# A change to a kernel

A Trainium2 kernel in Tile. Each change is traced through the code before it is run; then its result is given, and at the end why.

## The inputs

From the reference program:

~~~python
D_MODEL = 1024
BATCH = 1
SEQ = 2048
DEPTH = 1
N_MIXERS = 4
EPS = 1e-6
CONV_WIDTH = 31
HGRN_EXPAND = 128
HGRN_HEADS = D_MODEL // HGRN_EXPAND
HGRN_CHUNK = 64
POOL_WINDOWS = (2, 4, 8, 16)
POOL_GROUPS = len(POOL_WINDOWS)
POOL_DIM = D_MODEL // POOL_GROUPS
SB_HEADS = 16
SB_HEAD_DIM = D_MODEL // SB_HEADS
SB_BLOCK = 128
MOE_GROUPS = 4
MOE_EXPERTS_PER_GROUP = 8
MOE_EXPERTS = MOE_GROUPS * MOE_EXPERTS_PER_GROUP
MOE_TOP_K = 2
MOE_HIDDEN = D_MODEL // 2
MOE_BLOCK = 128
kernel_name = "hybrid_interleaved_conv_hgrn2_pool_stickbreak_hmoe"
_drawn_inputs = setup_inputs
def setup_inputs(seed: int = 0) -> dict:
    key = jax.random.key(seed)
    ks = iter(jax.random.split(key, 40))
    def nrm(shape, scale):
        return jax.random.normal(next(ks), shape, jnp.float32) * scale
    D = D_MODEL
    NA, NB, NC, ND = (_n_layers_of(m) for m in range(N_MIXERS))
    inv = D ** -0.5
    E, F = MOE_EXPERTS, MOE_HIDDEN
    return {
        "x": nrm((BATCH, SEQ, D), 1.0),
        "c": nrm((BATCH, D), 1.0),
        "ada_w": nrm((DEPTH, D, 6 * D), 0.5 * inv),
        "ada_b": nrm((DEPTH, 6 * D), 0.02),
        "norm_mix_g": 1.0 + nrm((DEPTH, D), 0.05),
        "norm_ffn_g": 1.0 + nrm((DEPTH, D), 0.05),
        "final_g": 1.0 + nrm((D,), 0.05),
        "conv_w_in": nrm((NA, D, 2 * D), inv),
        "conv_b_in": nrm((NA, 2 * D), 0.02),
        "conv_w_dw": nrm((NA, CONV_WIDTH, D), CONV_WIDTH ** -0.5),
        "conv_b_dw": nrm((NA, D), 0.02),
        "conv_ln_g": 1.0 + nrm((NA, D), 0.05),
        "conv_ln_b": nrm((NA, D), 0.02),
        "conv_w_out": nrm((NA, D, D), inv),
        "hgrn_w_in": nrm((NB, D, 4 * D), inv),
        "hgrn_lb_logits": nrm((DEPTH, D), 0.5),
        "hgrn_norm_g": 1.0 + nrm((NB, D), 0.05),
        "hgrn_w_out": nrm((NB, D, D), inv),
        "pool_w": nrm((NC, POOL_GROUPS, POOL_DIM, POOL_DIM), POOL_DIM ** -0.5),
        "pool_b": nrm((NC, D), 0.02),
        "pool_scale": 1.0 + nrm((NC, D), 0.1),
        "sb_w_qkv": nrm((ND, D, 3 * D), inv),
        "sb_w_out": nrm((ND, D, D), inv),
        "moe_w_rg": nrm((DEPTH, D, MOE_GROUPS), inv),
        "moe_b_rg": nrm((DEPTH, MOE_GROUPS), 0.01),
        "moe_w_re": nrm((DEPTH, D, E), inv),
        "moe_b_re": nrm((DEPTH, E), 0.01),
        "moe_w_gate": nrm((DEPTH, E, D, F), inv),
        "moe_w_up": nrm((DEPTH, E, D, F), inv),
        "moe_w_down": nrm((DEPTH, E, F, D), F ** -0.5),
    }
def setup_inputs(seed=0):
    import zlib
    import numpy as np
    out = dict(_drawn_inputs(seed))
    spreads = {}
    factors = {'ada_b': 2.886,
     'norm_mix_g': 4.592,
     'norm_ffn_g': 3.051,
     'conv_b_in': 8.0,
     'conv_b_dw': 7.935,
     'conv_ln_g': 4.365,
     'conv_ln_b': 8.0,
     'moe_b_rg': 8.0,
     'moe_b_re': 8.0}
    for name, (base, spread) in spreads.items():
        noise = np.random.default_rng([zlib.crc32(name.encode()), seed]).standard_normal(out[name].shape)
        drawn = base * np.exp(spread * noise) if base else spread * noise
        out[name] = __import__('jax').numpy.asarray(drawn.astype(out[name].dtype))
    for name, factor in factors.items():
        out[name] = (out[name] * factor).astype(out[name].dtype)
    return out
~~~

## The kernel

This version passes the check below. Parts that the changes do not touch are left out, as marked.

~~~python
import math
from contextlib import ExitStack
import concourse.bass as bass
import concourse.tile as tile
from concourse import mybir
from concourse._compat import with_exitstack
from concourse.bass import ds
F32 = mybir.dt.float32
F16 = mybir.dt.float16
F32R = mybir.dt.float32r
BF16 = mybir.dt.bfloat16
I32 = mybir.dt.int32
U32 = mybir.dt.uint32
AF = mybir.ActivationFunctionType
OP = mybir.AluOpType
AX = mybir.AxisListType
PSUM = bass.MemoryType.PSUM
DRAM = bass.MemoryType.DRAM
P = 128
T = 2048
D = 1024
KD = D // P
F = 512
KF = F // P
E = 32
OUT_ROWS = T + P
G = 4
EG = 8
NT = T // P
CH = 512
N = [512, 512, 512, 512]
NCH = len(N)
NS = NCH * KD
PIECES = [(c, 0, n) for c, n in enumerate(N)]
PIECES[-1:] = [(len(N) - 1, h * N[-1] // 2, N[-1] // 2) for h in range(2)]
T0 = [sum(N[:c]) for c in range(NCH)]
TPC = [n // P for n in N]
W = 31
HALO = W - 1
EPS = 1e-6
PROFILE = ([(3, 32), (3, 0), (2, 64), (2, 32), (2, 0), (1, 64), (1, 64)] + [(1, 32)] * 6 + [(1, 0)] * 9
           + [(0, 64)] * 8 + [(0, 32)] * 2)
EARLY = 2
EREST = PROFILE[0][1]
NEARLY = EARLY * 128 + EREST
NRB = T // P
NOV = T * 2 // P + E
def order():
    small = [p for p in range(E) if not PROFILE[p][0]]
    large = [p for p in range(E) if PROFILE[p][0] and p != LATE]
    steps, ahead = [], AHEAD
    def add(p, b):
        nonlocal ahead
        steps.append((p, b))
        rows = 128 if b >= 0 else PROFILE[p][1]
        ahead += {128: 17.0, 64: 11.5, 32: 6.5}[rows] - 3.0
    while large or small:
        p = None
        if large and (ahead <= 0 or not small or 0 in large):
            p = large.pop(0 if ahead <= LARGE or 0 in large or len(large) < 2 else -1)
        elif small:
            add(small[0], -1)
            ahead -= 17.5
            small.pop(0)
            continue
        n, r = PROFILE[p]
        for b in ([-1] if r else []) + [*range(n)]:
            if b > 0 and (p or b >= EARLY):
                while small and ahead > 0:
                    add(small.pop(0), -1)
                    ahead -= 17.5
            add(p, b)
        ahead -= 17.5
        if not p:
            ahead = AHEAD
    return steps + [(LATE, b) for b in range(PROFILE[LATE][0])]
LATE = 1
assert PROFILE[LATE][1] == 0
AHEAD, LARGE = 0.0, -5.0
ORDER = order()
RAWB, HLB = 5, 12
FIRSTL = 1
LASTU = 600
MOE_URGENT = 600
TAPS = [[(0, 18)] * 3 + [(2, 13)] * 5, [(2, 14)] * KD, [(1, 16)] * KD, [(2, 14)] * 5 + [(4, 7)] * 3]
MAXQ = max(q for t in TAPS for q, _ in t)
RW = CH + 4 * (MAXQ - 1)
WPB, WRB, UPB = 8, 1, 4
TMPB = {"nT": 1, "yo": 1, "acc2": 2, "prod": 3}
BANKS = {"po": 1, "pa": 1, "pg": 1, "tr": 2, "lg": 1, "acc": 1, "out": 1}
LAG_DW, LAG_LN, LAG_OUT = 1, 2, 3
DELAY = 2
AFT = (3, 4)
FIRST_AFTER = 2
URGENT = 1500
COLS = {}
_n = 0
for _name, _w in (("c", KD), ("adab", 48), ("gm", KD), ("gf", KD), ("b_in", 16), ("b_dw", KD),
                  ("ln_g", KD), ("ln_b", KD), ("w_dw", KD * W), ("w_pe", KD * 4 * MAXQ), ("w_r", KD * 36), ("prof", 3)):
    COLS[_name] = (_n, _n + _w)
    _n += _w
NCOLS = _n
class Ring:
    def __init__(s, pool, name, n, *a):
        s.pools, s.next = [pool(f"{name}{i}", 1, *a) for i in range(n)], 0
    def tile(s, shape, dt, name):
        s.next += 1
        return s.pools[(s.next - 1) % len(s.pools)].tile(shape, dt, tag="t", name=name)
@with_exitstack
def moe_kernel(ctx, tc, x, cols, ada, fing, w_in, w_out, b_r, wgu, wd, out):
    nc = tc.nc
    V, S, Q = nc.vector, nc.scalar, nc.gpsimd
    const = ctx.enter_context(tc.tile_pool(name="const", bufs=1, reuse_waits="tile"))
    dram = ctx.enter_context(tc.tile_pool(name="dram", bufs=1, space=DRAM))
    x2acc = dram.tile([T + P, D], F32, name="x2acc")
    x1n_d = dram.tile([T, D], F32, name="x1n_d")
    wi_d = dram.tile([2, KD, 2, P, 4 * 256], F32, name="wi_d")
    wo_d = dram.tile([2, KD, P, D], F32, name="wo_d")
    g2_d = dram.tile([1, D], F32, name="g2_d")
    u_d = dram.tile([KD, P, HALO + T], F32, name="u_d")
    tab_d = dram.tile([E * P * NRB, 3], I32, name="tab_d")
    ov_d = dram.tile([NOV, 3], I32, name="ov_d")
    tabv = tab_d[:].rearrange("(e o b) c -> e o b c", o=P, b=NRB)
    p1 = ExitStack()
    def ct(shape, dt=F32, name=None):
        return const.tile(shape, dt, name=name)
# ... lines 127 to 129 left out
    def col(name):
        a, b = COLS[name]
        return colt[:, a:b]
# ... lines 133 to 178 left out
    def pool(name, bufs=1, stack=None, **kw):
        return (stack or p1).enter_context(tc.tile_pool(name=name, bufs=bufs, reuse_waits="tile", **kw))
# ... lines 181 to 192 left out
    zp = pool("zp", KD)
    right = ExitStack()
    wr = pool("wr", WRB, right, side="right")
    rp = pool("rp", 1, right, side="right")
    up = pool("up", UPB, right, side="right")
    last_bank = ExitStack()
    ps = {tag: pool("ps_" + tag, n, space=PSUM, **({"stack": last_bank, "side": "right"} if tag == "out" else {}))
          for tag, n in BANKS.items()}
    wr2 = c1.tile([P, KD, 64], F32, name="wr2")
    two = c1.tile([P, 36], F32, name="two")
    V.tensor_tensor(two[:], ident[:, :36], ident[:, 64:100], op=OP.add)
    halo = c0.tile([P, KD, HALO], F32, name="halo")
    V.memset(halo[:], 0.0)
    ent = c2.tile([P, NT, 2, 3], I32, name="ent")
    Q.iota(ent[:].rearrange("p i q c -> p i (q c)"), pattern=[[P, NT], [0, 6]], base=0, channel_multiplier=1)
    ini = c0.tile([P, NRB, 3], I32, name="ini")
    V.memset(ini[:].bitcast(F32), 0.0)
    Q.iota(ini[:, :, 1], pattern=[[0, NRB]], base=T, channel_multiplier=1)
    ebase = c2.tile([P, E], F32, name="ebase")
    V.tensor_scalar(ebase[:], iota_row[:, :E], float(P * NRB), None, op0=OP.mult)
    euler = c2.tile([P, 4 * (G + 1)], F32, name="euler")
    V.memset(euler[:], math.e)
    def urgent(offset=URGENT):
        return tc.high_priority(offset=offset)
    def group(name, slot):
        return grp[slot].tile([P, 4, D], F32, tag="grp", name=name)
    def bank(tag, name):
        return ps[tag].tile([P, 512], F32, tag=tag, name=name)
    def tmp(tag, name, shape=(P, 512), dt=F32):
        return sp[tag].tile(list(shape), dt, tag=tag, name=name)
    def raw(name, early):
        pool, tag = (zp, "zz") if early else (wr, name)
        return pool.tile([P, D], F32, tag=tag, name=name)
    def rsqrt(dst, src, n, scale, tag="ms"):
        m = sm.tile([P, 4], F32, tag=tag, name="ms")
        V.tensor_scalar(m[:, :n], src, scale, EPS, op0=OP.mult, op1=OP.add)
        Q.tensor_tensor(dst, m[:, :n], mhalf[:, :n], op=OP.pow)
    ca32 = c0.tile([P, KD, 32], F32, name="ca32")
    V.tensor_copy(ca32[:], ca[:, :, None].to_broadcast([P, KD, 32]))
    def mod_block(b, early, banks=("out", "out")):
        with urgent():
            if banks[0] == "po":
                r = wp.tile([P, D], F32, tag="w", name="adar")
            else:
                r = raw("adar", early)
            nc.sync.dma_start(r[:], ada[b])
            pb = bank(banks[0], "modps")
# ... lines 240 to 249 left out
    def prep_load(c):
        xs = group("xs", c == 1)
        t0 = T0[c] // P
        if c == 1:
            with tc.issue_after(u_stores[2].ins):
                nc.sync.dma_start(xs[:, :TPC[c], :], x[T0[c]:T0[c] + N[c], :].rearrange("(i p) d -> p i d", p=P))
        elif c == 0:
            for i in range(TPC[c]):
                nc.sync.dma_start(xs[:, i, :], x[(t0 + i) * P:(t0 + i + 1) * P, :])
        else:
            nc.sync.dma_start(xs[:, :TPC[c], :], x[T0[c]:T0[c] + N[c], :].rearrange("(i p) d -> p i d", p=P))
        return xs
    def prep_norm(c, xs):
        with urgent():
            ss = sm.tile([P, 4], F32, tag="ss", name="ss")
            rs = sm.tile([P, 4], F32, tag="rs", name="rs")
            for i in range(TPC[c]):
                junk = tmp("nT", "junk", (P, D), BF16)
                S.activation(junk[:], xs[:, i, :], AF.Square, accum_out=ss[:, i:i + 1])
            rsqrt(rs[:, :TPC[c]], ss[:, :TPC[c]], TPC[c], 1.0 / D)
            for i in range(TPC[c]):
                S.activation(xs[:, i, :], xs[:, i, :], AF.Copy, scale=rs[:, i:i + 1])
    def parts(a):
        return a.rearrange("p (i q) -> p i q", q=P)
    def split(v, h, l):
        S.activation(h, v, AF.Copy)
        V.tensor_tensor(l, v, h.bitcast(F32), op=OP.subtract)
    def prep_tr(c, xs, k):
        with urgent():
            n = N[c]
            pb = bank("tr", "xT")
            for i in range(TPC[c]):
                nc.tensor.transpose(pb[:, i * P:(i + 1) * P], xs[:, i, k * P:(k + 1) * P], ident[:])
            h = hp[f"hh{k}"].tile([P, CH], F32R, name="hh", tag="h")
            l = hp[f"hl{k}"].tile([P, CH], F32R, name="hl", tag="h")
            v = xs[:, :TPC[c], k * P:(k + 1) * P]
            S.activation(v, parts(pb[:, :n]), AF.Identity, bias=modc[:, k:k + 1], scale=A1[:, k:k + 1])
            split(v, parts(h[:, :n]), parts(l[:, :n]))
            hT[k] = (h, l)
    def w_unit(c, src, dst, priority=1500):
        with urgent(priority):
            h = wp.tile([P, D], F32R, tag="w", name="wh")
            l = wp.tile([P, D], F32R, tag="w", name="wl")
            if c == 0:
                r = raw("wraw", src.tensor.name == w_in.tensor.name)
                nc.sync.dma_start(r[:], src)
                S.activation(h[:], r[:], AF.Copy)
                V.tensor_tensor(l[:], r[:], h[:].bitcast(F32), op=OP.subtract)
# ... lines 298 to 303 left out
    def gemm(po, w, xx, n):
        for k in range(KD):
            xh, xl = xx[k]
            wh, wl = (w[m][:, k * P:(k + 1) * P] if len(w) == 2 else w[2 * m + k // 4][:, k % 4 * P:(k % 4 + 1) * P]
                      for m in range(2))
            nc.tensor.matmul(po[:, :n], wh, xh[:, :n], start=(k == 0), stop=False)
            nc.tensor.matmul(po[:, :n], wh, xl[:, :n], start=False, stop=False)
            nc.tensor.matmul(po[:, :n], wl, xh[:, :n], start=False, stop=(k == KD - 1))
    def w_last(j):
        if j < KD // 2:
            return w_unit(NCH - 1, None, (wo_d[0, j], wo_d[1, j]), 1)
        w = []
        for m, tag in enumerate(("hh", "hl")):
            for h in range(2):
                t = hp[f"{tag}{2 * j + h - KD}"].tile([P, CH], F32R, name="wlast", tag="h")
                nc.sync.dma_start(t[:].bitcast(F32), wo_d[m, j][:, h * 512:(h + 1) * 512])
                w.append(t)
        return w
    u_stores = {}
    def conv_in(c, j):
        n = N[c]
        u = up.tile([P, HALO + CH], F32, tag="u", name="u")
        uv = u[:, HALO:HALO + n]
        pg = bank("pg", "pg")
        gemm(pg, w_unit(c, w_in[j, 1], (wi_d[0, j, 1], wi_d[1, j, 1])), hT, n)
        with urgent():
            V.tensor_copy(u[:, :HALO], halo[:, j, :])
            S.activation(uv, pg[:, :n], AF.Tanh, bias=bh[:, 8 + j:9 + j], scale=0.5)
        pa = bank("pa", "pa")
        gemm(pa, w_unit(c, w_in[j, 0], (wi_d[0, j, 0], wi_d[1, j, 0])), hT, n)
# ... lines 334 to 340 left out
    d32 = sm.tile([P, 32], F32, tag="d32", name="d32", bufs=1)
# ... lines 342 to 347 left out
    def pe_taps(c, j, acc):
        n = N[c]
        nq = TAPS[c][j][0]
        rw = n + 4 * (nq - 1)
        if c * KD + j == NS - 1:
            last = group("R", 0)[:].rearrange("p i d -> p (i d)")
            R = last[:, 4 * (D - RW):].rearrange("p (g w) -> p g w", g=4)
            Wd = last[:, 4 * (D - RW) - 128 * MAXQ:4 * (D - RW)].rearrange("p (q c) -> p q c", c=32)
        else:
            R = rp.tile([P, 4, RW], F32, tag="R", name="R")
            Wd = wdp.tile(shw, F32, tag="Wd", name="Wd")
        wj = col("w_pe")[:, j * 4 * MAXQ:(j + 1) * 4 * MAXQ]
        with urgent():
            Q.tensor_tensor(Wd[:, :, :], d32[:, None, :].to_broadcast(shw), wj[:, :, None].to_broadcast(shw), op=OP.mult)
            for s in range(4):
                rows[c * KD + j] = nc.sync.dma_start(R[32 * s:32 * s + 32, :, :rw],
                                  u_d[j][:, T0[c] + s:T0[c] + s + rw].rearrange("(g c) w -> c g w", g=4))
        for q in range(nq):
            for g in range(4):
# ... lines 367 to 369 left out
    def dw(c, j, u):
# ... lines 371 to 373 left out
        if TAPS[c][j][0]:
            acc = bank("pg" if c * KD + j == NS - 1 else "acc", "acc")
            pe_taps(c, j, acc)
        t0 = 4 * TAPS[c][j][0]
# ... lines 378 to 389 left out
        y = yp.tile([P, 512], F32, tag="y", name="y")
# ... lines 391 to 400 left out
    def shared(c, kind, make):
        if (c, kind) not in kept:
            kept[c, kind] = make()
        return kept[c, kind]
    kept = {}
    def layer_norm(c, o, n, ys):
        with urgent():
            i0, ni = o // P, n // P
            mv = sm.tile([P, 4, 2], F32, tag="mv", name="mv")
            t = shared(c, "t", lambda: group("t", 0))
            for i in range(i0, i0 + ni):
                st = sm.tile([P, 2, 6], F32, tag="st", name="st")
# ... lines 413 to 421 left out
                rstd = sm.tile([P, 1], F32, tag="rstd", name="rstd")
                nmr = sm.tile([P, 1], F32, tag="nmr", name="nmr")
# ... lines 424 to 427 left out
            for k in range(KD):
# ... lines 429 to 431 left out
                zz = shared(c, f"z{k}", lambda: zp.tile([P, 2, CH], F32R, tag="zz", name="zz"))
                z[k] = (zz[:, 0, o:o + n], zz[:, 1, o:o + n])
                v = t[:, i0:i0 + ni, k * P:(k + 1) * P]
                S.activation(v, parts(pb[:, :n]), AF.Silu, bias=col("ln_b")[:, k:k + 1], scale=col("ln_g")[:, k:k + 1])
                split(v, *(parts(a) for a in z[k]))
            return z
    def conv_out_load(c, o, n):
        if (c, o, n) == PIECES[-2]:
            xr = xq.tile([P, n // P, D], F32, name="xr")[:]
        else:
            xr = group("xr", 1)[:, :n // P, :]
        for i in range(n // P):
            nc.sync.dma_start(xr[:, i, :], x[T0[c] + o + i * P:T0[c] + o + (i + 1) * P, :])
        return xr, bank("lg" if o == 0 else "acc", "lg")
    def conv_out(c, o, n, j, z, xr, lg):
# ... lines 447 to 450 left out
        with urgent():
# ... lines 452 to 457 left out
            V.tensor_tensor(xv, pb[:, :n].rearrange("p (i d) -> p i d", d=P), xv, op=OP.add)
            pb = bank("pg" if end else "out", "nT")
            for i in range(n // P):
                nc.tensor.transpose(pb[:, i * P:(i + 1) * P], xr[:, i, j * P:(j + 1) * P], ident[:])
# ... lines 462 to 466 left out
    def finish(c, o, n, xr, lg):
# ... lines 468 to 470 left out
        ss = sm.tile([P, 4], F32, tag="ss", name="ss2")
        rs = sm.tile([P, 4], F32, tag="rs", name="rs2")
# ... lines 473 to 479 left out
        L = sm.tile([P, 4, 36], F32, tag="L", name="L")
# ... lines 481 to 489 left out
    def router_bank(c, o):
        return "acc" if c == NCH - 2 else "tr" if (c, o) == PIECES[-2][:2] else "out"
    def first_max(dst, src, mx, n, w):
        shp = [P, n, w]
        V.tensor_tensor(dst, src, mx[:, :, None].to_broadcast(shp), op=OP.is_equal)
        V.tensor_tensor(dst, dst, desc[:, None, EG - w:].to_broadcast(shp), op=OP.mult)
        m = sm.tile([P, 4], F32, tag="fm", name="fm")
        V.tensor_reduce(m[:, :n], dst, axis=AX.X, op=OP.max)
        V.tensor_tensor(dst, dst, m[:, :n, None].to_broadcast(shp), op=OP.is_equal)
    def routing(c, o, nt, L):
        n = nt // P
        L = L[:, :n, :]
        def st(shape, name, dt=F32):
            return rt4.tile(shape, dt, name=name, tag=name) if n == 4 else sm.tile(shape, dt, tag=name + "2", name=name, bufs=1)
# ... lines 504 to 519 left out
        M = st([P, 2, n, E], "M", BF16)
# ... lines 521 to 527 left out
    def routing_end(c, o, n, L, st, vals, M, Ms):
# ... lines 529 to 531 left out
        for i in range(n):
            sl = slice(i * E, (i + 1) * E)
            nc.tensor.matmul(pk[:, sl], upper[:], Ms[:, i, :], start=True, stop=False)
            cp = sm.tile([P, E], BF16, tag="cp", name="cp")
# ... lines 536 to 563 left out
        for i in range(n):
            for q in range(2):
                d = Q.indirect_dma_start(out=tab_d[:, :], out_offset=bass.IndirectOffsetOnAxis(ap=hi[:, q, i:i + 1].bitcast(U32), axis=0),
                                         in_=ent[:, i0 + i, q, :], in_offset=None).ins
                end = len(writes) == 2 * n - 1
                for w in writes:
                    if end:
                        tc.add_manual_dep(d, w.name, sync, reason="all of the table's entries")
                    else:
                        tc.declare_no_dep(d, w.name, reason="other places of the table")
                if writes and not end:
                    tc.add_manual_dep(d, table_end[0].name, sync, reason="the table as it was")
# ... lines 576 to 578 left out
    def first_expert():
        with urgent():
            pc = bank("acc", "pcs")
            nc.tensor.matmul(pc[:, :E], ones_bf[:], Cpre[:], start=True, stop=True)
            k = sm.tile([P, 2, E], F32, tag="fk", name="fk", bufs=1)
            V.scalar_tensor_tensor(k[:, 0], pc[:, :E], float(E), iota_row[:, :E], op0=OP.mult, op1=OP.subtract)
            V.tensor_reduce(e0[:, 0:1], k[:, 0], axis=AX.X, op=OP.max)
            V.tensor_scalar(oh0[:], k[:, 0], e0[:, 0:1], None, op0=OP.is_equal)
            V.tensor_tensor(k[:, 1], oh0[:], iota_row[:, :E], op=OP.mult)
            V.tensor_reduce(e0[:, 1:2], k[:, 1], axis=AX.X, op=OP.add)
            V.tensor_copy(E0[:], e0[0:1, 1:2])
    def first_rows():
        with urgent():
            pc = bank("acc", "pcs")
            nc.tensor.matmul(pc[:, :E], ones_bf[:], Cpre[:], start=True, stop=True)
            k = sm.tile([P, 2, E], F32, tag="fk", name="fk", bufs=1)
            V.tensor_tensor(k[:, 0], oh0[:], pc[:, :E], op=OP.mult)
            V.tensor_reduce(e0[:, 0:1], k[:, 0], axis=AX.X, op=OP.add)
            d = sm.tile([P, 1 + EARLY], F32, tag="fd", name="fd", bufs=1)
# ... lines 598 to 602 left out
            ft = ep.tile([P, EARLY, 3], I32, name="fte")
            nc.sync.dma_start(ft[:], tabv[ds(e, 1), :, 0:EARLY, :].rearrange("e o b c -> (e o) b c"))
            rt = ep.tile([P, 3], I32, name="rte")
            small_rows(rt, e, EARLY, EREST)
            for b in range(-1, EARLY):
                m = P // EREST if b < 0 else 1
                t = rt if b < 0 else ft[:, b, :]
                xg = ep.tile([P, D // m], F32, name=f"xge{b + 1}")
# ... lines 611 to 617 left out
    def small_rows(rt, e, b, rest):
        m = P // rest
        for g in range(m):
            nc.sync.dma_start(rt[g * rest:(g + 1) * rest, :], tabv[ds(e, 1), 0:rest, b, :].rearrange("e o c -> (e o) c"))
        V.tensor_scalar(rt[:, 0:2], rt[:, 0:2], float(m), pgrp[m][:], op0=OP.mult, op1=OP.add)
    wrv = col("w_r").rearrange("p (k n) -> p k n", k=KD)
    def mod_A2():
        V.scalar_tensor_tensor(A2[:], modc[:, 32:40], 1.0, col("gf"), op0=OP.add, op1=OP.mult)
        V.memset(wr2[:], 0.0)
        V.tensor_tensor(wr2[:, :, :36], wrv, A2[:, :, None].to_broadcast([P, KD, 36]), op=OP.mult)
    def mod_end():
        pc = bank("out", "pc")
        row = sm.tile([1, 2, 36], F32, tag="brt", name="brt", bufs=1)
        nc.sync.dma_start(row[:, 0], b_r)
        for k in range(KD):
            nc.tensor.matmul(pc[:1, :36], modc[:, 24 + k:25 + k], wrv[:, k, :], start=(k == 0), stop=(k == KD - 1))
        V.tensor_tensor(row[:, 1], pc[:1, :36], row[:, 0], op=OP.add)
        pc = bank("out", "pcb")
        nc.tensor.matmul(pc[:, :36], ones_f[0:1, :], row[:, 1], start=True, stop=True)
        V.tensor_copy(cst[:], pc[:, :36])
    def mod_g2():
        pb = bank("out", "g2t")
        nc.tensor.transpose(pb[:KD, :P], modc[:, 40:48], ident[:])
        g2 = sm.tile([KD, P], F32, tag="g2r", name="g2r", bufs=1)
        V.tensor_copy(g2[:], pb[:KD, :P])
        nc.scalar.dma_start(g2_d[:].rearrange("o (k p) -> (o k) p", p=P), g2[:])
        zt = tmp("yo", "zt")
        V.memset(zt[:], 0.0)
        for h in range(2):
            nc.scalar.dma_start(x2acc[T:T + P, h * 512:(h + 1) * 512], zt[:])
            nc.scalar.dma_start(out[T:T + P, h * 512:(h + 1) * 512], zt[:])
# ... lines 649 to 657 left out
    mods = list(range(16, 24)) + list(range(32, 40)) + list(range(24, 32)) + list(range(40, 48))
    us, ys, zs, outs, ends = {}, {}, {}, {}, []
    done = 0
    def begin(piece):
        c, o, n = piece
        zs[piece] = layer_norm(c, o, n, [ys[c * KD + k] for k in range(KD)])
        outs[piece] = conv_out_load(c, o, n)
    def part(piece, j):
        conv_out(*piece, j, zs[piece], *outs[piece])
        if j == KD - 1:
            return routing(*piece, finish(*piece, *outs[piece]))
    for s in range(NS + LAG_OUT):
        c, j = divmod(s, KD)
        if s < NS:
            us[s] = conv_in(c, j)
            if c + 1 < NCH:
                if j == 4:
                    xs = prep_load(c + 1)
                    if c == 0:
                        with tc.issue_after(u_stores[4].ins):
                            table_end[0] = nc.sync.dma_start(tab_d[:].rearrange("(e o b) c -> o e (b c)", o=P, b=NRB),
                                              ini[:].rearrange("p b c -> p (b c)")[:, None, :].to_broadcast([P, E, NRB * 3])).ins
                if j == 5:
                    prep_norm(c + 1, xs)
# ... lines 682 to 691 left out
        if 1 <= co < NCH:
            ends.append((s + DELAY, part(PIECES[co - 1], jo)))
        while ends and (ends[0][0] <= s or s == NS + LAG_OUT - 1):
            f = ends.pop(0)[1]
            if f:
# ... lines 697 to 700 left out
        for _ in range(2 if s < KD else 1 if s >= LAG_OUT + KD - 1 else 0):
            if mods:
                mod_block(mods.pop(0), s < KD)
                if not mods:
                    mod_g2()
        if s == KD:
# ... lines 707 to 711 left out
    ep = ctx.enter_context(tc.tile_pool(name="ep", bufs=1, side="right", reuse_waits="tile"))
    xq = pool("xq", side="right")
    with tc.issue_after(rows[NS - 2].ins), tc.issue_after(rows[NS - 1].ins):
        wlast = [w_last(j) for j in range(KD)]
    g2t = {m: ep.tile([P, D // m], F32, name=f"g2t{m}") for m in (1, 2, 4)}
# ... lines 717 to 729 left out
    n_ovt = ct([1, 1], I32, name="n_ovt")
    p2 = ExitStack()
    tb = p2.enter_context(tc.tile_pool(name="tb", bufs=1, reuse_waits="tile"))
    def tt(shape, name, dt=F32):
        return tb.tile(shape, dt, name=name)
    used = [0]
    def pst(shape, name):
        used[0] += shape[1]
        return spare[:shape[0], used[0] - shape[1]:used[0]]
    io = iota_row[:E, :E]
    with tc.high_priority(offset=URGENT):
# ... lines 741 to 756 left out
        PM = tt([E, E], "PM")
# ... lines 758 to 777 left out
    po = pst([E, 1], "povs")
    nc.tensor.matmul(po, upper[:E, :E], novb[:], start=True, stop=True)
    V.tensor_copy(nov[:, 1:2], po)
    V.tensor_tensor(nov[:, 2:3], nov[:, 0:1], nov[:, 1:2], op=OP.add)
    ov = tt([E, 3 * NOV + 1], "ov")
    iv = iota_row[:E, :NOV]
    mk = tt([E, NOV], "mk")
    ib = tt([E, NOV], "ib")
    V.tensor_scalar(mk[:], iv, nov[:, 1:2], None, op0=OP.is_ge)
    V.scalar_tensor_tensor(mk[:], iv, nov[:, 2:3], mk[:], op0=OP.is_lt, op1=OP.mult)
    V.tensor_scalar(ov[:, :NOV], mk[:], ce[:, 1:2], None, op0=OP.mult)
    V.tensor_scalar(ib[:], iv, nov[:, 1:2], nfull, op0=OP.subtract, op1=OP.add)
    V.tensor_tensor(ov[:, NOV:2 * NOV], ib[:], mk[:], op=OP.mult)
    V.tensor_scalar(ib[:], iv, nov[:, 1:2], rest, op0=OP.is_equal, op1=OP.mult)
    V.tensor_tensor(ov[:, 2 * NOV:3 * NOV], ib[:], mk[:], op=OP.mult)
    V.tensor_copy(ov[:, 3 * NOV:], nov[:, 0:1])
    pv = pst([1, 3 * NOV + 1], "pov")
    nc.tensor.matmul(pv, ones_f[:, 0:1], ov[:], start=True, stop=True)
    ovi = tt([1, 3 * NOV], "ovi", I32)
    V.tensor_copy(ovi[:], pv[:, :3 * NOV])
    V.tensor_copy(n_ovt[:], pv[:, 3 * NOV:])
    Q.dma_start(ov_d[:].rearrange("(o n) c -> o c n", o=1), ovi[:].rearrange("p (c n) -> p c n", c=3),
                allow_slow_non_contiguous=True)
    p2.close()
    last_bank.close()
    p3 = ExitStack()
    xg = Ring(pool, "xg", 3, p3)
    xg.next = 1
    xr = pool("xr", 1, p3)
    xp = pool("xp", 2, p3)
    xt = pool("xt", 2, p3)
    rw = pool("rw", RAWB, p3)
    hl = [pool(f"wx{n}", 1, p3) for n in range(HLB)]
    ps_g = p3.enter_context(tc.tile_pool(name="ps_g", bufs=3, space=PSUM, reuse_waits="tile"))
    ps_x = p3.enter_context(tc.tile_pool(name="ps_x", bufs=3, space=PSUM, reuse_waits="tile"))
    ps_d = p3.enter_context(tc.tile_pool(name="ps_d", bufs=2, space=PSUM, reuse_waits="tile"))
    es, tix = {0: first}, {}
    loads, scattered = [], []
    def number(p):
        if p not in es:
            with tc.issue_after(loads[-1].ins):
                es[p] = nc.sync.value_load(Ei[0:1, p:p + 1], min_val=0, max_val=E - 1)
        return es[p]
    def load_table(p):
        nf, rest = PROFILE[p]
        ft = rt = None
        if nf:
            ft = xr.tile([P, 4, 3], I32, tag="ft", name="ft", bufs=4)
            if p:
                nc.sync.dma_start(ft[:, :nf, :], tabv[ds(number(p), 1), :, 0:nf, :].rearrange("e o b c -> (e o) b c"))
            else:
                for b in range(EARLY, nf):
                    for o, c, n in ((0, b, EREST), (P - EREST, b + 1, 0)):
                        nc.sync.dma_start(ft[o:o + (P - EREST if n else EREST), b, :],
                                          tabv[ds(number(p), 1), n:(P if n else EREST), c, :].rearrange("e o c -> (e o) c"))
        if p and rest:
            rt = xr.tile([P, 3], I32, tag="rt", name="rt", bufs=4)
            small_rows(rt, number(p), nf, rest)
        tix[p] = ft, rt
    def load_expert(p, tiles=range(6)):
        e = number(p)
        raws, parts = ws.setdefault(p, ([], []))
        for n in tiles:
            src, o = (wgu, n * 2048) if n < 4 else (wd, (n - 4) * 2048)
            r = rw.tile([P, 2048], F32, tag="raw", name="wraw")
            with tc.high_priority(offset=0 if len(ws) > 1 else 3 * URGENT):
                loads.append(nc.sync.dma_start(r[:], src[ds(e, 1), :, o:o + 2048].rearrange("o p n -> (o p) n")))
            raws.append((r,))
            if p is not None and PROFILE[p][0]:
                h = hl[2 * n].tile([P, 2048], F32R, tag="hl", name="wh")
                l = hl[2 * n + 1].tile([P, 2048], F32R, tag="hl", name="wl")
                for q in range(2):
                    o = slice(q * 1024, (q + 1) * 1024)
                    S.activation(h[:, o], r[:, o], AF.Copy)
                    (Q if len(ws) == 1 and n % 3 == 2 else V).tensor_tensor(l[:, o], r[:, o], h[:, o].bitcast(F32), op=OP.subtract)
                parts.append((h, l))
    class Step:
        def __init__(s, p, b, m, split=None):
            s.p, s.b, s.m, s.split = p, b, m, m == 1 if split is None else split
            s.w = P // m
            s.n = D // m
        def entry(s, t):
            s.gi, s.si, s.gate = (t[:, q:q + 1].bitcast(F32 if q == 2 else U32) for q in range(3))
        def gather(s):
            if s.p == 0 and s.b in early:
                t, s.xg = early[s.b]
                s.entry(t)
                return
            if s.p not in tix:
                load_table(s.p)
            ft, rt = tix[s.p]
            t = ft[:, s.b, :] if s.split else rt
            s.entry(t)
            s.fetch()
        def fetch(s):
            s.xg = xg.tile([P, D], F32, name="xg")
            Q.indirect_dma_start(out=s.xg[:, :s.n], out_offset=None, in_=x1n_d[:].rearrange("t (m n) -> (t m) n", m=s.m),
                                 in_offset=bass.IndirectOffsetOnAxis(ap=s.gi, axis=0))
        def x_tr(s):
            m, nk = s.m, KD // s.m
            s.xh = xt.tile([P, KD, P], F32R if s.split else F32, tag="xh", name="xh")
            if s.split:
                s.xl = xt.tile([P, KD, P], F32R, tag="xl", name="xl")
            for k0 in range(0, nk, 4):
                nq = min(4, nk)
                ps = ps_x.tile([P, 4, P], F32, tag="x", name="psx")
                for q in range(nq):
                    nc.tensor.transpose(ps[:, q, :], s.xg[:, (k0 + q) * P:(k0 + q + 1) * P], ident[:])
                sl = slice(k0, k0 + nq)
                if m == 1:
                    for q in range(nq):
                        k = k0 + q
                        S.activation(ps[:, q, :], ps[:, q, :], AF.Identity, bias=modc[:, 24 + k:25 + k],
                                     scale=A2[:, k:k + 1])
                else:
                    v = ps[:, :nq, :].rearrange("p q (g t) -> p q g t", g=m)
                    shp = [P, nq, m, s.w]
                    def pk(a):
                        return a.rearrange("p (g q) -> p q g", g=m)[:, :, :, None].to_broadcast(shp)
                    V.tensor_tensor(v, v, pk(A2[:]), op=OP.mult)
                    dst = s.xh[:, sl, :].rearrange("p q (g t) -> p q g t", g=m)
                    V.tensor_tensor(dst, v, pk(modc[:, 24:32]), op=OP.add)
                if m == 1:
                    S.activation(s.xh[:, sl, :], ps[:, :nq, :], AF.Copy)
                if s.split:
                    V.tensor_tensor(s.xl[:, sl, :], ps[:, :nq, :], s.xh[:, sl, :].bitcast(F32), op=OP.subtract)
        def products(s, outs, parts, ws, k, nk, first, last):
            m, w, n = s.m, s.w, s.n
            per = nk // m
            q, g = k % per, k // per
            st = [t[:, q, g * w:(g + 1) * w] for t in parts]
            pairs = [(0, 0), (1, 0), (0, 1)] if s.split else [(0, 0)]
            for x, y in pairs:
                a, z = first and (x, y) == (0, 0), last and (x, y) == pairs[-1]
                for o in range(max(2, m)):
                    c = n if m > 1 else 512
                    mv = ws[y][:, (k % 2) * D + o * c:(k % 2) * D + (o + 1) * c]
                    if m == 1:
                        nc.tensor.matmul(outs[o][:], st[x], mv, start=a, stop=z)
                    else:
                        nc.tensor.matmul(outs[0][o * w:(o + 1) * w, :n], st[x], mv, start=a, stop=z,
                                         tile_position=(0, o * w))
        def gate_up(s, ks):
            if 0 in ks:
                s.pg = [ps_g.tile([P, 512], F32, tag="g", name="pg") for _ in range(2 if s.m == 1 else 1)]
            parts = (s.xh, s.xl) if s.split else (s.xh,)
            for k in ks:
                s.products(s.pg, parts, ws[s.p][s.split][k // 2], k, KD, k == 0, k == KD - 1)
        def act(s):
            s.hid = xp.tile([P, F], F32, tag="sg", name="sg")
            w = min(2, 4 // s.m)
            for i, ps in enumerate(s.pg):
                v = ps[:, :w * 256].rearrange("p (q a n) -> p q a n", a=2, n=P)
                o = s.hid[:, i * 256:i * 256 + w * P].rearrange("p (q n) -> p q n", n=P)
                S.activation(o, v[:, :, 0, :], AF.Silu)
                V.scalar_tensor_tensor(o, v[:, :, 1, :], s.gate, o, op0=OP.mult, op1=OP.mult)
        def hid_tr(s):
            nk = KF // s.m
            ps = ps_x.tile([P, KF, P], F32, tag="x", name="psh")
            for q in range(nk):
                nc.tensor.transpose(ps[:, q, :], s.hid[:, q * P:(q + 1) * P], ident[:])
            s.hh = xp.tile([P, KF, P], F32R if s.split else F32, tag="hh", name="hidh")
            S.activation(s.hh[:, :nk, :], ps[:, :nk, :], AF.Copy)
            if s.split:
                s.hlo = xp.tile([P, KF, P], F32R, tag="hlo", name="hidl")
                V.tensor_tensor(s.hlo[:, :nk, :], ps[:, :nk, :], s.hh[:, :nk, :].bitcast(F32), op=OP.subtract)
        def down(s):
            ys = xp.tile([P, D], F32, tag="ys", name="ys")
            n = min(512, s.n)
            outs = [ps_d.tile([P, 512], F32, tag="d", name="pd") for _ in range(2 if s.m == 1 else 1)]
            parts = (s.hh, s.hlo) if s.split else (s.hh,)
            for k in range(KF):
                s.products(outs, parts, ws[s.p][s.split][4 + k // 2], k, KF, k == 0, k == KF - 1)
            with tc.high_priority(offset=MOE_URGENT):
                for i, ps in enumerate(outs):
                    sl = slice(i * n, (i + 1) * n)
                    V.tensor_tensor(ys[:, sl], ps[:, :n], g2t[s.m][:, sl], op=OP.mult)
            s.ys = ys
            if s.p != LATE:
                Q.indirect_dma_start(out=x2acc[:].rearrange("t (m n) -> (t m) n", m=s.m),
                                     out_offset=bass.IndirectOffsetOnAxis(ap=s.si, axis=0),
                                     in_=ys[:, :s.n], in_offset=None, compute_op=OP.add)
        def norm(s):
            xa = xg.tile([P, D], F32, name="xa")
            at = bass.IndirectOffsetOnAxis(ap=s.si, axis=0)
            Q.indirect_dma_start(out=xa[:], out_offset=None, in_=x2acc[:, :], in_offset=at)
            V.tensor_tensor(s.ys[:], s.ys[:], xa[:], op=OP.add)
            final(xa[:], s.ys[:])
            d = Q.indirect_dma_start(out=out[:, :], out_offset=at, in_=xa[:], in_offset=None)
            for o in scattered:
                tc.declare_no_dep(d.ins, o.ins.name, reason="other rows")
            scattered.append(d)
    steps = []
    for p, b in ORDER:
        steps.append(Step(p, b, 1 if b >= 0 else P // PROFILE[p][1]))
    ws = {}
    def start(s):
        if s.p not in ws:
            load_expert(s.p)
        with tc.high_priority(offset=MOE_URGENT):
            s.x_tr()
    def ahead(n):
        if n < len(steps):
            with tc.high_priority(offset=MOE_URGENT):
                steps[n].gather()
    def further_blocks():
        n_ov = nc.values_load(n_ovt[0:1, 0:1], min_val=0, max_val=NOV)
        with tc.For_i(0, n_ov, 1) as i:
            et = xr.tile([1, 3], I32, tag="et", name="et", bufs=1)
            nc.sync.dma_start(et[:], ov_d[ds(i, 1), :])
            thr = xr.tile([P, 1], I32, tag="thr", name="thr", bufs=1)
            nc.sync.dma_start(thr[:], ov_d[ds(i, 1), 2:3].to_broadcast([P, 1]))
            e = nc.sync.value_load(et[0:1, 0:1], min_val=0, max_val=E - 1)
            eb = nc.sync.value_load(et[0:1, 1:2], min_val=0, max_val=NRB - 1)
            ix = xr.tile([P, 3], I32, tag="ix", name="ix", bufs=1)
            nc.sync.dma_start(ix[:], tabv[ds(e, 1), :, ds(eb, 1), :].rearrange("e o b c -> (e o) (b c)"))
            on = xr.tile([P, 3], F32, tag="on", name="on", bufs=1)
            V.tensor_scalar(on[:, 2:3], pcol[:], float(T), None, op0=OP.add)
            V.tensor_copy(on[:, 0:1], thr[:])
            V.tensor_tensor(on[:, 0:1], pcol[:], on[:, 0:1], op=OP.is_ge)
            V.tensor_copy(on[:, 1:2], ix[:, 1:2])
            V.tensor_scalar(on[:, 1:2], on[:, 1:2], on[:, 2:3], on[:, 0:1], op0=OP.subtract, op1=OP.mult)
            V.tensor_tensor(on[:, 1:2], on[:, 1:2], on[:, 2:3], op=OP.add)
            V.tensor_copy(ix[:, 1:2], on[:, 1:2])
            V.tensor_tensor(ix[:, 2:3].bitcast(F32), ix[:, 2:3].bitcast(F32), on[:, 0:1], op=OP.mult)
            es[None] = e
            s = Step(None, 0, 1, False)
            s.entry(ix)
            s.fetch()
            s.x_tr()
            load_expert(None)
            s.gate_up(range(KD))
            s.act()
            s.hid_tr()
            s.down()
    def final(dst, src):
        ss = xr.tile([P, 1], F32, tag="ss", name="ss", bufs=4)
        S.activation(dst, src, AF.Square, accum_out=ss[:])
        V.tensor_scalar(ss[:], ss[:], 1.0 / D, EPS, op0=OP.mult, op1=OP.add)
        Q.tensor_tensor(ss[:], ss[:], mhalf[:, 0:1], op=OP.pow)
        V.scalar_tensor_tensor(dst, src, ss[:], fg[:], op0=OP.mult, op1=OP.mult)
    def final_norm():
        for i in range(NT):
            t = rw.tile([P, 2048], F32, tag="raw", name="ft")
            nc.sync.dma_start(t[:, :D], x2acc[i * P:(i + 1) * P, :])
            final(t[:, D:], t[:, :D])
            nc.scalar.dma_start(out[i * P:(i + 1) * P, :], t[:, D:])
    new = next(n for n, s in enumerate(steps) if s.p)
    ahead(0)
    ahead(1)
    start(steps[0])
    late = []
    for n in range(len(steps) + 1):
        s = steps[n] if n < len(steps) else None
        t = steps[n - 1] if n > 0 else None
        after = {AFT[0]: counts, AFT[1]: sorted_}
        if s:
            with tc.issue_after(after[2 * n].ins) if 2 * n in after else ExitStack():
                s.gate_up(range(0, 4))
        if t:
            with tc.high_priority(offset=MOE_URGENT):
                t.hid_tr()
        if s:
            with tc.issue_after(after[2 * n + 1].ins) if 2 * n + 1 in after else ExitStack():
                s.gate_up(range(4, 8))
            with tc.high_priority(offset=MOE_URGENT):
                s.act()
            if n + 1 == new:
                load_expert(steps[new].p, range(FIRSTL))
                ahead(new)
                load_expert(steps[new].p, range(FIRSTL, 6))
            if n + 2 != new:
                ahead(n + 2)
            if n + 1 < len(steps):
                start(steps[n + 1])
        if t:
            t.down()
            if t.p == LATE:
                late.append(t)
        if n == 8:
            fg = early[0][1]
            nc.sync.dma_start(fg[:], fing.to_broadcast([P, D]))
        if s and s.p == LATE and s.b == 0:
            further_blocks()
            final_norm()
        for q in late[:-1] if n < len(steps) else list(late):
            with tc.high_priority(offset=LASTU if q is late[-1] else 0):
                q.norm()
            late.remove(q)
    p3.close()
def host_layout(inputs):
    import numpy as np
    f = lambda n: np.asarray(inputs[n])
    c = np.ascontiguousarray
    def colv(v):
        return v.reshape(-1, P).T
    x = f("x").reshape(T, D)
    w_dw = f("conv_w_dw")[0].reshape(W, KD, P).transpose(2, 1, 0).reshape(P, KD * W)
    w_pe = f("conv_w_dw")[0][:4 * MAXQ].reshape(MAXQ, 4, KD, 4, 32).transpose(1, 4, 2, 3, 0).reshape(P, KD * 4 * MAXQ)
    w_r = np.concatenate([f("moe_w_rg")[0], f("moe_w_re")[0]], axis=1)
    w_r = w_r.reshape(KD, P, 36).transpose(1, 0, 2).reshape(P, KD * 36)
    prof = np.zeros((P, 3), np.float32)
    for p, (n, r) in enumerate(PROFILE):
        prof[p] = (n, n * P + r, r)
    cols = np.concatenate([
        colv(f("c")[0]), colv(f("ada_b")[0]), colv(f("norm_mix_g")[0]), colv(f("norm_ffn_g")[0]),
        colv(f("conv_b_in")[0]), colv(f("conv_b_dw")[0]), colv(f("conv_ln_g")[0]), colv(f("conv_ln_b")[0]),
        w_dw, w_pe, w_r, prof], axis=1)
    return {
        "x": c(x),
        "cols": c(cols),
        "ada": c(f("ada_w")[0].reshape(KD, P, 48, P).transpose(2, 1, 0, 3).reshape(48, P, KD * P)),
        "fing": c(f("final_g").reshape(1, D)),
        "w_in": c(f("conv_w_in")[0].reshape(KD, P, 2, KD, P).transpose(3, 2, 1, 0, 4).reshape(KD, 2, P, KD * P)),
        "w_out": c(f("conv_w_out")[0].reshape(KD, P, KD, P).transpose(2, 1, 0, 3).reshape(KD, P, KD * P)),
        "b_r": c(np.concatenate([f("moe_b_rg")[0], f("moe_b_re")[0]]).reshape(1, 36)),
        "wgu": c(np.stack([f("moe_w_gate")[0].reshape(E, KD, P, KF, P), f("moe_w_up")[0].reshape(E, KD, P, KF, P)], axis=4)
                 .transpose(0, 2, 1, 3, 4, 5).reshape(E, P, KD * 2 * F)),
        "wd": c(f("moe_w_down")[0].reshape(E, KF, P, D).transpose(0, 2, 1, 3).reshape(E, P, KF * D)),
    }
_INS = ["x", "cols", "ada", "fing", "w_in", "w_out", "b_r", "wgu", "wd"]
def kernel(**inputs):
    import numpy as np
    import concourse.bacc as bacc
# ... lines 1102 to 1105 left out
    for name in _INS:
        a = host[name]
        arrays[f"in_{name}"] = a
        args.append(nc.dram_tensor(f"in_{name}", a.shape, mybir.dt.from_np(a.dtype), kind="ExternalInput").ap())
    out = nc.dram_tensor("out_0", (OUT_ROWS, D), F32, kind="ExternalOutput").ap()
# ... lines 1111 to 1115 left out
~~~

## The check

Each version is built for the chip and then run in the instruction-level simulator with its race detector on. The run must end, and the outputs must be finite and agree with the reference within bounds. A version can fail by a data race, a semaphore race, a deadlock, NaN or inf, wrong values, a read of memory that it has not written, or a refusal by the build. The simulator fills memory that was never written with NaN and refuses most reads of bytes that still belong to an earlier tile. Tile gives a tile its slot at its first write; tiles of one tag take their slots in the order in which the code first writes them, while other ready work may be reordered; a deadlock over slots is found when the kernel is built.

## Change 1, to the kernel above

~~~diff
--- before.py
+++ after.py
@@ -81,6 +81,7 @@
 RAWB, HLB = 5, 12
 FIRSTL = 1
 LASTU = 600
+LOOPN = 25
 MOE_URGENT = 600
 TAPS = [[(0, 18)] * 3 + [(2, 13)] * 5, [(2, 14)] * KD, [(1, 16)] * KD, [(2, 14)] * 5 + [(4, 7)] * 3]
 MAXQ = max(q for t in TAPS for q, _ in t)
@@ -815,7 +816,7 @@
     loads, scattered = [], []
     def number(p):
         if p not in es:
-            with tc.issue_after(loads[-1].ins):
+            with tc.issue_after(loads[-1].ins) if loads else ExitStack():
                 es[p] = nc.sync.value_load(Ei[0:1, p:p + 1], min_val=0, max_val=E - 1)
         return es[p]
     def load_table(p):
@@ -1057,8 +1058,10 @@
         if n == 8:
             fg = early[0][1]
             nc.sync.dma_start(fg[:], fing.to_broadcast([P, D]))
+        if n == LOOPN:
+            further_blocks()
+            loads.clear()
         if s and s.p == LATE and s.b == 0:
-            further_blocks()
             final_norm()
         for q in late[:-1] if n < len(steps) else list(late):
             with tc.high_priority(offset=LASTU if q is late[-1] else 0):
~~~

### Trace

1. Diff, in order.
 - A constant `LOOPN = 25` is added.
 - `number(p)` enters `tc.issue_after(loads[-1].ins)` only if `loads` is non-empty, otherwise an empty `ExitStack()`.
 - At `n == LOOPN`, `further_blocks()` is called and `loads` is cleared. This touches tags `raw`, `xh`, `sg`, `hh`, `ys`, the `xg` ring, banks `g`, `x`, `d`, DRAM `x2acc`, and sync registers.
 - The same call leaves the `s.p == LATE and s.b == 0` branch, where `final_norm()` stays.

2. Which steps surround n = 25? `order()` by hand, ahead = 0:
 - Steps 0–7 are (0,-1),(0,0),(0,1),22,23,24,25,(0,2).
 - Steps 8 and 9 are 21 and 20, leaving ahead at -7.
 - Expert 2 gives step 10 (2,-1), 11 (2,0), 12 and 13 (26, 27), 14 (2,1), ahead -6.
 - Expert 3 gives 15–19 (with 28, 29), ahead -10.
 - Expert 4 gives 20, 21 (30), 22, ahead -13.5.
 - Expert 5 (1,64) gives 23 and 24, ahead -8.5.
 - Expert 6 (1,64) gives 25 = (6,-1) and 26 = (6,0), ahead -3.5. Then `large.pop(-1)` gives 27 = (19,0), and 28 is (7,-1).

3. State when the loop is reached. Trip 25 has issued gate_up and act of step 25, `ahead(27)`, `start(steps[26])` and `t.down()` of step 24. Step 26 shares expert 6, so `if s.p not in ws` skips a load. No new expert is half loaded.

4. Slots of `raw`, RAWB = 5: does something held across the loop starve it? Step 25 has m = 2 and `split` False, so its products read `ws[6][0]`, the raw tiles. Its down, at n = 26, reads raws 4 and 5 after the loop, so two slots stay held. Raws 0–3 are finished: split into `hl`, and read by step 25's gate_up. Raw 5 reuses a freed slot. The splits into `hl[8..11]` need expert 5's down, which is step 24's, already issued.

5. Three slots therefore serve the loop's six loads. Loads 0, 1, 2 go in; load 3 needs load 0 released, which `ws[...][k // 2]` for k = 0, 1 does; loads 4 and 5 follow k = 2, 3 and k = 4, 5. None of those matmuls needs a later load, and `load_expert(None)` makes no h/l pair. The chain advances, so no cycle forms.

6. Other slots:
 - `sg` (2): step 25's hid, plus one for the loop.
 - `xh` (2): step 26's, plus one.
 - `hh` and `ys`: step 24 is through its down, so one of two is enough.
 - `xg` ring of three: step 27 holds one and step 26's has been transposed; the loop takes another.
 - `g` needs 2 of 3, step 25's bank having been read by `act`; `d` has both after step 24's down drains.

7. Does `loads.clear()` leave an empty index? At n = 26, `ahead(28)` calls `number(7)` before `start(steps[27])` appends anything. `loads` is then empty and the new `if loads else ExitStack()` covers it. Without the clear, `loads[-1]` would name a DMA inside the loop body. `number(19)` ran in `ahead(27)`, ahead of the loop.

8. Register of `es[19]`: it is read on sync before the loop and used by `load_expert(19)` afterwards. The loop writes `e` and `eb` through separate value_loads and stores only `es[None]`. No printed line rewrites expert 19's value; preserving it across the loop is the register allocator's work.

9. Data of the loop: `n_ovt` and `ov_d` are written in the routing section, before any step; `tabv` is complete there too. The earlier position gains no unwritten read.

10. Order on `x2acc`: the Trainium skill's DMA page warns that an accumulating DMA loses updates if another write lands in between. The loop's down scatters with `compute_op=OP.add`, as do steps 25 onwards up to the LATE ones. All name the same tracked `x2acc` tile, and no `declare_no_dep` covers these scatters (only those to `out` and the table), so Tile adds waits. Summation order merely rounds differently.

11. Does `final_norm()` still see everything? At LATE b = 0 the last non-LATE step's `t.down()` precedes it, and the loop is far earlier. LATE blocks add through `norm`, which reads `x2acc` and overwrites their rows of `out`. `late` is empty at n = 25.

12. Weighing: no fault was followed to an end. The riskiest new access is the loop's raw loads with only three free slots, closed by `ws[y]` being read in order k // 2. Second is `es[19]` living across the loop. A pass is expected.

Verdict before the run: it passes the check (chance of passing: 84 in 100).

### Result

The version deadlocked.

~~~text
DeadlockException: Deadlock detected!
Tile wraw_11867 (needed by I-11797, BassTileLoopBlock from kernel.py::986) is waiting for a slot of tag 'raw' of pool 'rw' (bufs=5); only 2 of that tag's slots are held (by wraw_11645, wraw_11653), but this control-flow block can't start until as many are free as its body uses.
If the tiles on a line above must be live at the same time, raise bufs= for their tag or give some of them another tag.
  line 1114, in kernel: with tile.TileContext(nc, schedule_with_timeline_sim=True) as tc:
~~~

## Trying a fix

The message names `wraw_11867`, needed by the loop block I-11797: tag `raw` has 5 slots, `wraw_11645` and `wraw_11653` hold 2, and the block cannot start on the remaining 3. The body's six loads recycle all 5 slots, so all 5 must be free at entry; step 5 of the trace instead admitted loads one by one. By the recounted `order()`, step 25 is `(6,-1)`, unsplit, and its `down` in trip 26 reads expert 6's raw tiles 4 and 5. The call placed at `LOOPN = 25` sits before that reader. Trip 26 alone is insufficient: `start(steps[27])` loads expert 19, whose last splits need `hl` tiles held until step 26's `down`. This repair puts the loop after step 25's `down` and before expert 19's loads: `LOOPN = 26` supplies the first, deferring that one `start` the second.

~~~diff
--- before.py
+++ after.py
@@ -82,5 +82,5 @@
 FIRSTL = 1
 LASTU = 600
-LOOPN = 25
+LOOPN = 26
 MOE_URGENT = 600
 TAPS = [[(0, 18)] * 3 + [(2, 13)] * 5, [(2, 14)] * KD, [(1, 16)] * KD, [(2, 14)] * 5 + [(4, 7)] * 3]
@@ -1050,5 +1050,5 @@
             if n + 2 != new:
                 ahead(n + 2)
-            if n + 1 < len(steps):
+            if n + 1 < len(steps) and n != LOOPN:
                 start(steps[n + 1])
         if t:
@@ -1062,4 +1062,5 @@
             further_blocks()
             loads.clear()
+            start(steps[n + 1])
         if s and s.p == LATE and s.b == 0:
             final_norm()
~~~

Step 26 is split, so expert 6's raw tiles are free once copied to `hl` and read by step 25's `down`, and all 5 slots can open. The body also finds 3 banks `x`, 2 banks `d`, 2 of 3 banks `g`, and one of two `sg` slots. Gathers 27 and 28 hold two `xg` pools; the loop takes the third, step 26's. The remaining risk is `es[19]` and `es[7]` living in sync registers across the loop, or a hidden ordering fault; a pass is likelier. Chance of passing: 77 in 100.

The patched version passed the check.

The run confirms that the block starts once expert 6's raw tiles are free and expert 19's loads come after it; the patched version was not run on a chip. It cures the fault, giving up expert 19's loads, and step 27's `x_tr`, ahead of the loop. The deferral was not tested apart from `LOOPN = 26`. The result does not show whether the loop's body ran, so `es[19]` across executed iterations stays open.

## Why change 1 failed

The deciding rule is in the message: a control-flow block "can't start until as many are free as its body uses". Step 25's `down`, traced behind the loop, could not go first, since its `pd` and `ys` follow the body's tiles of tags `d` and `ys`. Before the change the call followed `t.down()` at the first LATE step. Expert 1 is split, so its raw tiles free up once its `h`/`l` halves are made.

On a chip. The build stops while the instructions are being ordered, so no program exists and nothing reaches a chip.

The trace in hindsight. Step 5 holds the error. Step 4 rightly found two raw slots held past the loop, and the order of steps in step 2 recounts correctly. Step 5 then said "Three slots therefore serve the loop's six loads" and let slots pass from load to load inside the body. That assumed the block may start with some of its slots free and be fed as it runs. The loop is scheduled as a discrete unit, so its demand has to be met at entry.

Step 5's "no cycle forms" and step 12's "closed by `ws[y]` being read in order k // 2" fall with it.

Step 6 counted the other tags that it names, `x` not among them, with one slot for the loop each, or two for the banks `g` and `d`. The message names only `raw`, and the patched version enters the loop one step later with `start(steps[27])` deferred, so its pass does not confirm those counts for n = 25.

To carry over. When a runtime loop is moved between steps of a software pipeline, add for each tag the slots its whole body uses to the slots of tiles that the body does not use and whose last user cannot be scheduled ahead of the loop, such as a reader traced after it whose own output tiles follow the body's in their tags. The total must fit `bufs` when the block starts, so passing slots from tile to tile inside the body cannot make up for slots that are held at entry.
